# A change to a kernel

A Trainium2 kernel in raw Bass for eight cores. Each change is traced through the code before it is run; then its result is given, and at the end why.

## The inputs

From the reference program:

~~~python
D_MODEL = 1024
BATCH = 16
SEQ = 2048
DEPTH = 1
DEC_BATCH = 128
DEC_SEQ = 8
PAST_LEN = 16384
D_MIX = D_MODEL
D_ATT = D_MIX // 2
D_RET = D_MIX - D_ATT
HEAD_DIM_A = 64
N_HEADS_A = D_ATT // HEAD_DIM_A
N_KV_HEADS_A = 2
GROUP_A = N_HEADS_A // N_KV_HEADS_A
KV_W = N_KV_HEADS_A * HEAD_DIM_A
WINDOW = 128
BLOCK_A = WINDOW
N_HEADS_R = 4
HEAD_DIM_R = D_RET // N_HEADS_R
CHUNK_R = 128
ROPE_BASE = 10000.0
LN_EPS = 1e-5
GN_EPS = 1e-5
DEEPNORM_ALPHA = float((2 * DEPTH) ** 0.25)
DEEPNORM_BETA = float((8 * DEPTH) ** -0.25)
SPLIT_SIZES = (D_ATT, KV_W, KV_W, D_ATT, D_RET, D_RET, D_RET, D_RET)
D_IN = sum(SPLIT_SIZES)
SPLIT_POINTS = [int(s) for s in np.cumsum(SPLIT_SIZES)[:-1]]
def setup_inputs(seed: int = 0) -> dict:
    key = jax.random.key(seed)
    ks = jax.random.split(key, 16)
    nrm = jax.random.normal
    f32 = jnp.float32
    return {
        "x_prompt": nrm(ks[0], (BATCH, SEQ, D_MODEL), f32),
        "x_sample": nrm(ks[1], (DEC_BATCH, DEC_SEQ, D_MODEL), f32),
        "c_prompt": nrm(ks[2], (BATCH, D_MODEL), f32),
        "c_sample": nrm(ks[3], (DEC_BATCH, D_MODEL), f32),
        "cache_k_win": nrm(ks[4], (DEPTH, DEC_BATCH, WINDOW, N_KV_HEADS_A, HEAD_DIM_A), f32),
        "cache_v_win": nrm(ks[5], (DEPTH, DEC_BATCH, WINDOW, N_KV_HEADS_A, HEAD_DIM_A), f32),
        "state_ret": 0.5 * nrm(ks[6], (DEPTH, DEC_BATCH, N_HEADS_R, HEAD_DIM_R, HEAD_DIM_R), f32),
        "w_ada": 0.5 * D_MODEL ** -0.5 * nrm(ks[7], (DEPTH, D_MODEL, 3 * D_MODEL), f32),
        "b_ada": 0.02 * nrm(ks[8], (DEPTH, 3 * D_MODEL), f32),
        "w_in": D_MODEL ** -0.5 * nrm(ks[9], (DEPTH, D_MODEL, D_IN), f32),
        "attn_sinks": 0.5 * nrm(ks[10], (DEPTH, N_HEADS_A), f32),
        "ret_gn_w": 1.0 + 0.02 * nrm(ks[11], (DEPTH, D_RET), f32),
        "w_out": DEEPNORM_BETA * D_MIX ** -0.5 * nrm(ks[12], (DEPTH, D_MIX, D_MODEL), f32),
        "ln_w": 1.0 + 0.02 * nrm(ks[13], (DEPTH, D_MODEL), f32),
        "ln_b": 0.02 * nrm(ks[14], (DEPTH, D_MODEL), f32),
    }
~~~

## The kernel

This version passes the check below. Parts that the changes do not touch are left out, as marked.

~~~python
import math
from contextlib import ExitStack
import numpy as np
import ml_dtypes
import concourse.bass as bass
import concourse.mybir as mybir
from concourse.bass_utils import run_bass_kernel_spmd
F32 = mybir.dt.float32
BF16 = mybir.dt.bfloat16
AF = mybir.ActivationFunctionType
ALU = mybir.AluOpType
P = 128
D = 1024
DIN = 3328
NT = 16
NB = 2
NS = 16
NCORES = 8
PAST = 16384
C_QA, C_K, C_V, C_GA, C_QR, C_KR, C_VR, C_GR = 0, 512, 640, 768, 1280, 1792, 2304, 2816
LN_EPS = 1e-5
GN_EPS = 1e-5
ALPHA = float(2.0 ** 0.25)
GAM = [1.0 - 2.0 ** (-5.0 - h) for h in range(4)]
def _bf(a):
    return np.asarray(a, dtype=np.float32).astype(ml_dtypes.bfloat16)
# ... lines 27 to 32 left out
    def tab(pos):
        ang = (pos.astype(np.float32)[:, None] * inv[None, :]).astype(np.float32)
        cs = np.cos(ang).astype(np.float32)
        sn = np.sin(ang).astype(np.float32)
        return np.concatenate([cs, cs, -sn, sn], axis=1).astype(np.float32)
# ... lines 38 to 65 left out
def build_program():
    nc = bass.Bass("TRN2", target_bir_lowering=False)
    es = ExitStack()
    def din(name, shape, dt=F32):
        return nc.dram_tensor(name, list(shape), dt, kind="ExternalInput").ap()
    def dout(name, shape, dt=F32):
        return nc.dram_tensor(name, list(shape), dt, kind="ExternalOutput").ap()
# ... lines 73 to 106 left out
    def sb(name, shape, dt):
        return es.enter_context(nc.sbuf_tensor(name, list(shape), dt))
# ... lines 109 to 120 left out
    kaT = sb("kaT", [P, 2, 512], BF16)
    qkr = sb("qkr", [P, 8, 128], BF16)
    qkrT = sb("qkrT", [P, 8, 128], BF16)
    ks_b = sb("ks_b", [P, 4, 128], BF16)
    vr_b = sb("vr_b", [P, 4, 128], BF16)
# ... lines 126 to 155 left out
    ps = es.enter_context(nc.psum_tensor("ps", [P, 4096], F32))
    def bank(k, lo=0, hi=512):
        return ps[:, k * 512 + lo:k * 512 + hi]
    def banks(k, n=2):
        return ps[:, k * 512:(k + n) * 512]
    def bankb(k):
        return ps[:, k * 512:(k + 1) * 512].bitcast(BF16)
# ... lines 163 to 178 left out
    NSL = 9
# ... lines 180 to 187 left out
    UNITS = [(0, n) for n in range(NT)] + [None] + [(1, n) for n in range(NT)]
    U = len(UNITS)
    SM = NT
    FIRST = [0, 4, 8, 12, 16, 17, 21, 25, 29]
    CHUNKS = {g: [("q", 0), ("q", 1), ("q", 2), ("q", 3), ("k", 0)] for g in range(9)}
    CHUNKS[4] = [("q", 0), ("k", 0)]
    TSLOT = {15: [(4, 0), (4, 1)], 16: [(5, c) for c in range(5)], 19: [(6, 0), (6, 1)], 20: [(6, 2), (6, 3), (6, 4)]}
# ... lines 195 to 199 left out
    TORDER = [(0, c) for c in range(5)] + [gc for u in sorted(TSLOT) for gc in TSLOT[u]]
    HSLOT = {1: [(1, 0, 8)], 3: [(2, 0, 4)], 4: [(2, 4, 8)], 7: [(3, 0, 4)], 8: [(3, 4, 8)], 15: [(5, 0, 8)], 18: [(6, 0, 8)],
             20: [(7, 0, 4)], 21: [(7, 4, 8)], 24: [(8, 0, 4)], 25: [(8, 4, 8)]}
    S_HSLOT = 12
    S_CHUNK_AT = [3, 6, 8, 11, 13]
    H_DONE = {0: 1}
# ... lines 206 to 208 left out
    T_BEFORE = [5 + sum(len(TSLOT[s]) for s in TSLOT if s < k) for k in range(U + 1)]
    def at(u):
        return u + 1
    def t_at(g, c):
        return TORDER.index((g, c)) + 1
    def group_of(u):
        return max(g for g in range(9) if FIRST[g] <= u)
    def prompts(u):
        return sum(1 for k in range(u + 1) if UNITS[k] is not None)
    def with_prev(u):
        return sum(1 for k in range(u + 1) if UNITS[k] is not None and UNITS[k][1] > 0)
    def carried(u):
        return sum(1 for k in range(u + 1) if UNITS[k] is not None and UNITS[k][1] < NT - 1)
    def first_tile(u):
        return UNITS[u] is not None and UNITS[u][1] == 0
    def last_tile(u):
        return UNITS[u] is not None and UNITS[u][1] == NT - 1
    def h_src(u, kc):
        if u == SM:
            return hTs[:, kc, :]
        g = group_of(u)
        t = u - FIRST[g]
        return hTg[g % 2][:, kc, t * 128:(t + 1) * 128]
    def sem(name):
        return es.enter_context(nc.semaphore(name))
    def sems(names):
        return [sem(n) for n in names.split()]
    d_c0, d_bc, d_c1, d_c2, d_ln, d_xl, d_kc, d_vc, d_out, d_kf, d_vf, d_sp, d_gbc, d_c3, d_mt = sems(
        "d_c0 d_bc d_c1 d_c2 d_ln d_xl d_kc d_vc d_out d_kf d_vf d_sp d_gbc d_c3 d_mt")
    d_wa = [sem("d_wa%d" % k) for k in range(6)]
    d_wi = {k: sem("d_wi_" + k) for k in wsb}
    d_wo = [sem("d_wo%d" % k) for k in range(5)]
    d_x = [sem("d_x%d" % k) for k in range(2)]
    d_tab = [sem("d_tab%d" % k) for k in range(2)]
    d_y = [sem("d_y%d" % k) for k in range(2)]
    d_ss = [sem("d_ss%d" % k) for k in range(NSL)]
    d_so = [sem("d_so%d" % k) for k in range(NSL)]
    (t_cond, t_g18, t_T, t_zqk, t_zvr, t_zg, t_zva, t_sc, t_dS, t_Sc, t_Sp, t_u, t_o, t_mix, t_qkr, t_y,
     t_Sn, t_Scc, t_oT, t_dSs, t_us) = sems(
        "t_cond t_g18 t_T t_zqk t_zvr t_zg t_zva t_sc t_dS t_Sc t_Sp t_u t_o t_mix t_qkr t_y "
        "t_Sn t_Scc t_oT t_dSs t_us")
    (a_ct, a_esink, a_hT, a_T, a_kf, a_vf, a_vr, a_va, a_tg, a_Ec, a_Ep, a_Sbf, a_mixR, a_mixT, a_qkrT, a_on,
     a_En, a_Ecc, a_Sbs, a_oT, a_uT) = sems(
        "a_ct a_esink a_hT a_T a_kf a_vf a_vr a_va a_tg a_Ec a_Ep a_Sbf a_mixR a_mixT a_qkrT a_on "
        "a_En a_Ecc a_Sbs a_oT a_uT")
    (v_scT, v_cond, v_g18, v_gnwf, v_wo, v_hTs, v_P, v_gy, v_lnr, v_Ec, v_Ep, v_S, v_vpe, v_rot, v_gc, v_mixA, v_vpl,
     v_sg, v_lnc, v_En, v_Ecc, v_Snw, v_last, v_step) = sems(
        "v_scT v_cond v_g18 v_gnwf v_wo v_hTs v_P v_gy v_lnr v_Ec v_Ep v_S v_vpe v_rot v_gc v_mixA v_vpl "
        "v_sg v_lnc v_En v_Ecc v_Snw v_last v_step")
    p_ones, p_qk, p_ks, p_rstd, p_rsl, p_vm4, p_yout = sems("p_ones p_qk p_ks p_rstd p_rsl p_vm4 p_yout")
    def pe_program(e):
        def wait_h(g):
            if g == 4:
                e.wait_ge(v_hTs, 1)
            else:
                e.wait_ge(a_hT, H_DONE[g])
        def project(u, bk, key, done):
            w = wsb[key].shape[2]
            if u in FIRST and key == "qr":
                wait_h(FIRST.index(u))
            for kc in range(8):
                ins = e.matmul(bank(bk, 0, w), h_src(u, kc), wsb[key][:, kc, :], start=kc == 0, stop=kc == 7)
            if done is not None:
                ins.then_inc(done, 1)
        def project_T(g, c, bk):
# ... lines 274 to 286 left out
            ins.then_inc(t_T, 1)
        def qk_transposes(u):
            e.wait_ge(p_qk, at(u))
            e.wait_ge(v_rot, at(u))
            for h in range(8):
                ins = e.transpose(bankb(0)[:, h * 128:(h + 1) * 128], qkr[:, h, :], identb[:])
            ins.then_inc(t_qkr, 1)
        def mixed_transposes(u):
            e.wait_ge(v_mixA, at(u))
            e.wait_ge(a_mixR, at(u))
            for c in range(8):
                ins = e.transpose(bankb(4)[:, c * 128:(c + 1) * 128], mixed[:, c * 128:(c + 1) * 128], identb[:])
            ins.then_inc(t_mix, 1)
        def out_half(nh):
            for kc in range(8):
                ins = e.matmul(bank(2 + nh), mixT[:, kc, :], wog[:, kc, nh * 512:(nh + 1) * 512], start=kc == 0, stop=kc == 7)
            return ins
        def out_projection(u):
            e.wait_ge(d_mt, 16 * at(u))
            if u == 0:
                e.wait_ge(d_wo[4], 16)
                e.wait_ge(v_wo, 4)
            out_half(0)
            out_half(1).then_inc(t_y, 1)
        def score_matrix(u):
            e.wait_ge(a_qkrT, at(u))
            if u > 0:
                e.wait_ge(v_gc, u)
            for h in range(4):
                ins = e.matmul(bank(6, h * 128, (h + 1) * 128), qkrT[:, 4 + h, :], qkrT[:, h, :], start=True, stop=True)
            ins.then_inc(t_sc, 1)
        def scores(u, kind, done):
            g = group_of(u)
            k = u if kind == "c" else u - 1
            gk = group_of(k)
            t, tk = u - FIRST[g], k - FIRST[gk]
            for kv in range(2):
                lo, hi = 64 * kv, 64 * kv + 64
                ins = e.matmul(bank(4 + kv), kaT[lo:hi, gk % 2, tk * 128:(tk + 1) * 128],
                               qaT[lo:hi, g % 2, :, t * 128:(t + 1) * 128], start=True, stop=True)
            ins.then_inc(done, 1)
        def chunk_in_seven(u, index):
            todo = TSLOT.get(u, [])
            if index < len(todo):
                if index == 0:
                    e.wait_ge(a_vr, at(u + 1))
                else:
                    e.wait_ge(a_T, t_at(*todo[index]) - 1)
                project_T(*todo[index], 7)
        def chunk_in_four(u):
            todo = TSLOT.get(u, [])
            if len(todo) > 1:
                e.wait_ge(v_mixA, at(u))
                project_T(*todo[1], 4)
        def gate_columns():
            for nh in range(2):
                e.wait_ge(d_wa[4 + nh], 16)
                for kc in range(8):
                    ins = e.matmul(bank(2 + nh)[0:18, :], scT[:, kc, :], stage[2 + nh][:, kc, :], start=kc == 0, stop=kc == 7)
            ins.then_inc(t_g18, 1)
        def attend(u, n):
            e.wait_ge(v_Ec, prompts(u))
            if n > 0:
                e.wait_ge(v_Ep, with_prev(u))
            for kv in range(2):
                for i in range(4):
                    o = bank(4 + kv, i * 65, i * 65 + 65)
                    ins = e.matmul(o, Eb[:, 0, kv * 512 + i * 128:kv * 512 + (i + 1) * 128], va1[:, u % 3, kv, :],
                                   start=True, stop=n == 0)
                    if n > 0:
                        ins = e.matmul(o, Eb[:, 1, kv * 512 + i * 128:kv * 512 + (i + 1) * 128], va1[:, (u - 1) % 3, kv, :],
                                       start=False, stop=True)
            ins.then_inc(t_o, 1)
        e.wait_ge(v_scT, 1)
# ... lines 361 to 369 left out
        for c in range(4):
            project_T(0, c, 4 + c)
        e.wait_ge(d_wi["ka"], 16)
        e.wait_ge(a_T, 1)
        project_T(0, 4, 4)
        e.wait_ge(v_cond, 4)
        e.wait_ge(d_wi["qr"], 16)
        project(0, 0, "qr", None)
        e.wait_ge(d_wi["kr"], 16)
        project(0, 1, "kr", t_zqk)
        e.wait_ge(d_wi["vr"], 16)
        e.wait_ge(a_T, 4)
        project(0, 7, "vr", t_zvr)
        e.wait_ge(d_wi["ga"], 16)
        project(0, 2, "ga", None)
        e.wait_ge(d_wi["gr"], 16)
        project(0, 3, "gr", t_zg)
        e.wait_ge(d_c1, 80)
        qk_transposes(0)
        e.wait_ge(d_wi["va"], 16)
        project(0, 1, "va", t_zva)
        for u in range(U + 1):
            live = u < U
            nxt = u + 1 < U
            if live and u != SM:
                n = UNITS[u][1]
                score_matrix(u)
                e.wait_ge(p_ks, at(u))
                e.wait_ge(a_vr, at(u))
                e.wait_ge(a_T, T_BEFORE[u])
                for h in range(4):
                    ins = e.matmul(bank(7, h * 128, (h + 1) * 128), ks_b[:, h, :], vr_b[:, h, :], start=True, stop=True)
                ins.then_inc(t_dS, 1)
                if u > 0:
                    e.wait_ge(v_mixA, u)
                scores(u, "c", t_Sc)
                if nxt:
                    project(u + 1, 0, "qr", None)
                e.wait_ge(v_P, at(u))
                if n > 0:
                    e.wait_ge(a_Sbf, carried(u - 1))
                for h in range(4):
                    if n > 0:
                        e.matmul(bank(6, h * 128, (h + 1) * 128), qkrT[:, h, :], Sbf[:, h, :], start=True, stop=False)
                    ins = e.matmul(bank(6, h * 128, (h + 1) * 128), Pr[:, h, :], vr_b[:, h, :], start=n == 0, stop=True)
                ins.then_inc(t_u, 1)
                if nxt:
                    e.wait_ge(a_va, at(u))
                    project(u + 1, 1, "kr", t_zqk)
                if n > 0:
                    e.wait_ge(a_Ec, prompts(u))
                    scores(u, "p", t_Sp)
                if u == 1:
                    e.wait_ge(v_sg, at(u))
                    gate_columns()
                if nxt:
                    e.wait_ge(v_S, prompts(u))
                    project(u + 1, 7, "vr", t_zvr)
                e.wait_ge(v_sg, at(u))
                if u == 1:
                    e.wait_ge(v_g18, 1)
                if u == U - 1:
                    e.wait_ge(d_mt, 16 * u)
                    out_half(0)
                    attend(u, n)
                    out_half(1).then_inc(t_y, 1)
                else:
                    if u > 0:
                        out_projection(u - 1)
                    attend(u, n)
                if nxt:
                    chunk_in_seven(u, 0)
                    qk_transposes(u + 1)
                    if u > 0:
                        e.wait_ge(v_gy, u)
                    project(u + 1, 2, "ga", None)
                    project(u + 1, 3, "gr", t_zg)
                    chunk_in_four(u)
                    chunk_in_seven(u, 2)
                    project(u + 1, 1, "va", t_zva)
            elif live:
                score_matrix(u)
                e.wait_ge(v_mixA, u)
                e.wait_ge(a_T, t_at(4, 1))
                for kv in range(2):
                    lo, hi = 64 * kv, 64 * kv + 64
                    ins = e.matmul(bank(4 + kv), kaT[lo:hi, 0, 0:128], qaT[lo:hi, 0, :, 0:128], start=True, stop=True)
                ins.then_inc(t_Sn, 1)
                project(u + 1, 0, "qr", None)
                e.wait_ge(a_va, at(u))
                project(u + 1, 1, "kr", t_zqk)
                e.wait_ge(a_En, 1)
                e.wait_ge(d_kc, 16)
                for s in range(NS):
                    for kv in range(2):
                        lo, hi = 64 * kv, 64 * kv + 64
                        ins = e.matmul(bank(4 + kv, s * 32, s * 32 + 32), kTc[lo:hi, s, :], qaT[lo:hi, 0, :, s * 8:s * 8 + 8],
                                       start=True, stop=True)
                ins.then_inc(t_Scc, 1)
                e.wait_ge(v_sg, at(u))
                out_projection(u - 1)
                e.wait_ge(v_P, at(u))
                e.wait_ge(p_vm4, 1)
                e.wait_ge(p_ks, at(u))
                e.wait_ge(v_gy, u)
                for it in range(16):
                    h, q = divmod(it, 4)
                    if q == 0:
                        e.matmul(bank(6, h * 128, (h + 1) * 128), vr_b[:, h, :], Pr[:, h, :], start=True, stop=False)
                    e.wait_ge(a_Sbs, it + 1)
                    for s in range(4):
                        c0 = h * 128 + (4 * q + s) * 8
                        ins = e.matmul(bank(6, c0, c0 + 8), Sbs[it % 2][:, s, :], qkrT[:, h, (4 * q + s) * 8:(4 * q + s) * 8 + 8],
                                       start=False, stop=q == 3 and s == 3)
                    ins.then_inc(t_us, 1)
                    if it >= 2:
                        e.wait_ge(v_Snw, it - 1)
                    e.matmul(bank(2 + it % 2), ks_b[32 * q:32 * q + 32, h, :],
                             vm4[32 * q:32 * q + 32, h, :, :], start=True, stop=True).then_inc(t_dSs, 1)
                    if it in S_CHUNK_AT:
                        index = S_CHUNK_AT.index(it)
                        e.wait_ge(a_T, t_at(5, index) - 1)
                        project_T(5, index, 7)
                    if it == 5:
                        e.wait_ge(v_En, 1)
                        e.wait_ge(a_Ecc, 1)
                        for kv in range(2):
                            rows = ps[0:65, (4 + kv) * 512:(5 + kv) * 512]
                            e.matmul(rows, va1[:, u % 3, kv, :],
                                     Eb[:, 0, kv * 512:(kv + 1) * 512].rearrange("p (i s j) -> p s i j", i=4, s=16),
                                     start=True, stop=False)
                            if kv == 0:
                                e.wait_ge(v_Ecc, 1)
                                e.wait_ge(d_vc, 16)
                            for s in range(NS):
                                ins = e.matmul(rows[:, s * 32:s * 32 + 32], va1c[:, s, kv, :],
                                               Eb[:, 1, kv * 512 + s * 32:kv * 512 + s * 32 + 32], start=False, stop=s == NS - 1)
                        ins.then_inc(t_oT, 1)
                    if it == 10:
                        e.wait_ge(d_c3, 32)
                        e.wait_ge(a_oT, 1)
                        for kv in range(2):
                            for i in range(4):
                                ins = e.transpose(bank(4 + kv, i * 65, i * 65 + 65),
                                                  oTs[:, kv * 512 + i * 128:kv * 512 + (i + 1) * 128], identf[0:65, 0:65])
                        ins.then_inc(t_o, 1)
                qk_transposes(u + 1)
                e.wait_ge(a_T, t_at(5, 4))
                project(u + 1, 7, "vr", t_zvr)
                e.wait_ge(a_uT, 1)
                for h in range(4):
                    ins = e.transpose(bank(6, h * 128, (h + 1) * 128), uTs[:, h * 128:(h + 1) * 128], identf[:])
                ins.then_inc(t_u, 1)
                e.wait_ge(v_Snw, 16)
                project(u + 1, 2, "ga", None)
                project(u + 1, 3, "gr", t_zg)
                project(u + 1, 1, "va", t_zva)
            else:
                mixed_transposes(u - 1)
                e.wait_ge(a_mixT, 1)
                e.wait_ge(v_gy, u - 1)
                for nh in range(2):
                    out_half(nh).then_inc(t_y, 1)
    def act_program(e):
        def modulate(g, k0, k1):
            b = 0 if g < 4 else 1
            e.wait_ge(d_xl, 16 * (g + 1))
            if g >= 2:
                e.wait_ge(t_zva, at(FIRST[g - 1] - 1))
            if g == 6:
                e.wait_ge(t_o, at(SM))
                e.wait_ge(t_u, at(SM))
            for kc in range(k0, k1):
                ins = e.activation(out=hTg[g % 2][:, kc, :], in_=xTg[:, kc, :], func=AF.Identity,
                                   bias=condT[:, kc, b:b + 1], scale=condT[:, 8 + kc, b:b + 1])
            ins.then_inc(a_hT, 1)
        def evacuate_T(g, c, bk):
            kind, i = CHUNKS[g][c]
            e.wait_ge(t_T, t_at(g, c))
            if g == 4:
                if kind == "q":
                    e.copy(qaT[:, 0, :, 0:128], bank(bk).rearrange("p (i t) -> p i t", i=4)).then_inc(a_T, 1)
                else:
                    e.wait_ge(d_kf, 16)
                    e.copy(kf[:], bank(bk, 0, 128)).then_inc(a_kf, 1)
                    e.copy(kaT[:, 0, 0:128], bank(bk, 0, 128)).then_inc(a_T, 1)
            elif kind == "q":
                e.copy(qaT[:, g % 2, i, :], bank(bk)).then_inc(a_T, 1)
            else:
                if g in (3, 8):
                    if g == 8:
                        e.wait_ge(d_kf, 32)
                    e.copy(kf[:], bank(bk, 384, 512)).then_inc(a_kf, 1)
                e.copy(kaT[:, g % 2, :], bank(bk)).then_inc(a_T, 1)
        def evacuate_vr(u):
            e.wait_ge(t_zvr, at(u))
            e.copy(vr_b[:].rearrange("p h d -> p (h d)"), bank(7)).then_inc(a_vr, 1)
        def evacuate_va(u):
            e.wait_ge(t_zva, at(u))
            if u in (SM - 1, SM, U - 1):
                if u > SM - 1:
                    e.wait_ge(d_vf, 16 if u == SM else 32)
                e.copy(vf[:], bank(1, 0, 128)).then_inc(a_vf, 1)
            if u == 0:
                e.wait_ge(p_ones, 1)
            e.copy(va1[:, u % 3, :, 0:64], bank(1, 0, 128).rearrange("p (h d) -> p h d", h=2)).then_inc(a_va, 1)
        def evacuate_qkrT(u):
            e.wait_ge(t_qkr, at(u))
            e.copy(qkrT[:].rearrange("p a b -> p (a b)"), bankb(0)).then_inc(a_qkrT, 1)
        def tanh_gates(u):
            e.wait_ge(t_zg, at(u))
            if u > 0:
                e.wait_ge(v_sg, u)
            e.activation(out=tg[:], in_=banks(2), func=AF.Tanh, scale=0.5).then_inc(a_tg, 1)
        def scale_groups(u):
            e.wait_ge(v_gc, at(u))
            e.wait_ge(p_rstd, at(u))
            if u > 0:
                e.wait_ge(d_mt, 16 * u)
            for h in range(4):
                ins = e.activation(out=mixed[:, 512 + h * 128:640 + h * 128], in_=rc[:, h, :], func=AF.Copy, scale=rstd[:, h:h + 1])
            ins.then_inc(a_mixR, 1)
        def scale_out(u):
            e.wait_ge(v_lnc, at(u))
            e.wait_ge(p_rsl, at(u))
            e.activation(out=ot[:, u % 2, :], in_=ot[:, u % 2, :], func=AF.Copy, scale=rsl).then_inc(a_on, 1)
        def evacuate_mixT(u):
            e.wait_ge(t_mix, 1)
            e.wait_ge(t_y, u)
            e.copy(mixT[:].rearrange("p a b -> p (a b)"), bankb(4)).then_inc(a_mixT, 1)
        e.wait_ge(d_c0, 16)
        e.activation(out=ctg[:], in_=cT[:], func=AF.Tanh, scale=0.5).then_inc(a_ct, 1)
        e.wait_ge(v_cond, 4)
# ... lines 603 to 606 left out
        tanh_gates(0)
        evacuate_qkrT(0)
        evacuate_va(0)
        e.wait_ge(d_c1, 80)
        e.activation(out=esink[:], in_=esink[:], func=AF.Exp, bias=float(math.log(2.0))).then_inc(a_esink, 1)
        for u in range(U + 2):
# ... lines 613 to 615 left out
            if live and u != SM:
                n = UNITS[u][1]
                e.wait_ge(t_Sc, prompts(u))
                e.activation(out=Eb[:, 0, :], in_=banks(4), func=AF.Exp, scale=0.125).then_inc(a_Ec, 1)
                if u >= 2 and u < U - 1:
                    scale_out(u - 2)
                if n > 0:
                    e.wait_ge(t_Sp, with_prev(u))
                    e.activation(out=Eb[:, 1, :], in_=banks(4), func=AF.Exp, scale=0.125).then_inc(a_Ep, 1)
                if u == U - 1:
                    scale_out(u - 2)
                if n < NT - 1:
                    e.wait_ge(v_S, prompts(u))
                    e.wait_ge(t_u, at(u))
                    e.copy(Sbf[:].rearrange("p h e -> p (h e)"), Sst[:].rearrange("p h e -> p (h e)")).then_inc(a_Sbf, 1)
                if nxt:
                    evacuate_vr(u + 1)
                scale_groups(u)
                for g, k0, k1 in HSLOT.get(u, []):
                    modulate(g, k0, k1)
                if nxt:
                    if todo:
                        evacuate_T(*todo[0], 7)
                    evacuate_qkrT(u + 1)
                    tanh_gates(u + 1)
                    for index, (g, c) in enumerate(todo[1:]):
                        evacuate_T(g, c, 4 if index == 0 else 7)
                    evacuate_va(u + 1)
            elif live:
                e.wait_ge(t_Sn, 1)
                e.activation(out=Eb[:, 0, :], in_=banks(4), func=AF.Exp, scale=0.125).then_inc(a_En, 1)
                scale_out(u - 2)
                for it in range(16):
                    if it == 1:
                        e.wait_ge(t_Scc, 1)
                        e.activation(out=Eb[:, 1, :], in_=banks(4), func=AF.Exp, scale=0.125).then_inc(a_Ecc, 1)
                    e.wait_ge(d_ss[it % NSL], 16 * (it // NSL + 1))
                    if it >= 2:
                        e.wait_ge(t_us, it - 1)
                    e.copy(Sbs[it % 2].rearrange("p s e -> p (s e)"), Ssl[it % NSL]).then_inc(a_Sbs, 1)
                    if it - 2 in S_CHUNK_AT:
                        evacuate_T(5, S_CHUNK_AT.index(it - 2), 7)
                    if it == 7:
                        e.wait_ge(t_oT, 1)
                        for kv in range(2):
                            ins = e.copy(oTs[:, kv * 512:(kv + 1) * 512].rearrange("p (i s j) -> p s i j", i=4, s=16),
                                         ps[0:65, (4 + kv) * 512:(5 + kv) * 512].rearrange("p (s i j) -> p s i j", s=16, i=4))
                        ins.then_inc(a_oT, 1)
                e.wait_ge(t_us, 16)
                e.copy(uTs, bank(6)).then_inc(a_uT, 1)
                evacuate_qkrT(u + 1)
                evacuate_vr(u + 1)
                scale_groups(u)
                tanh_gates(u + 1)
                evacuate_va(u + 1)
            elif u == U:
                evacuate_mixT(u - 1)
                scale_out(u - 2)
    def dve_program(e):
        steps = [0]
        def step(ins):
            ins.then_inc(v_step, 1)
            steps[0] += 1
        def after_steps():
            e.wait_ge(v_step, steps[0])
        def modulate_sample():
            e.wait_ge(d_xl, 16 * 5)
            e.wait_ge(t_zva, at(FIRST[3] - 1))
            x4 = xT[:, 0:1024].rearrange("p (c s j) -> p c s j", c=8, s=16)
            sc4 = condT[:, 8:16, 2:18].unsqueeze(3).broadcast_to([P, 8, 16, 8])
            sh4 = condT[:, 0:8, 2:18].unsqueeze(3).broadcast_to([P, 8, 16, 8])
            step(e.tensor_tensor(x4, x4, sc4, ALU.mult))
            after_steps()
            e.tensor_tensor(hTs.rearrange("p c (s j) -> p c s j", s=16), x4, sh4, ALU.add).then_inc(v_hTs, 1)
        def rotate_cos(u):
            e.wait_ge(t_zqk, at(u))
            e.wait_ge(d_tab[u % 2], 16 * (u // 2 + 1))
            if u > 0:
                e.wait_ge(p_qk, u)
            cc = tabt[:, u % 2, 0:128].unsqueeze(1).broadcast_to([P, 8, 128])
            e.tensor_tensor(rA[:].rearrange("p (h d) -> p h d", h=8), banks(0).rearrange("p (h d) -> p h d", h=8), cc, ALU.mult)
        def rotate_sin(u):
            z4 = banks(0).rearrange("p (h t d) -> p h t d", h=8, t=2)
            b4 = rB[:].rearrange("p (h t d) -> p h t d", h=8, t=2)
            s0 = tabt[:, u % 2, 128:192].unsqueeze(1).broadcast_to([P, 8, 64])
            s1 = tabt[:, u % 2, 192:256].unsqueeze(1).broadcast_to([P, 8, 64])
            e.tensor_tensor(b4[:, :, 0, :], z4[:, :, 1, :], s0, ALU.mult)
            e.tensor_tensor(b4[:, :, 1, :], z4[:, :, 0, :], s1, ALU.mult).then_inc(v_rot, 1)
        def silu_gates(u):
            e.wait_ge(a_tg, at(u))
            if u >= 2:
                e.wait_ge(v_mixA, u - 1)
                e.wait_ge(v_gc, u - 1)
            e.scalar_tensor_tensor(sg[:, u % 2, :], tg[:], 1.0, banks(2), ALU.add, ALU.mult).then_inc(v_sg, 1)
        def group_stats(u):
            e.wait_ge(t_u, at(u))
            for h in range(4):
                step(e.bn_stats(st_gn[:, h * 6:(h + 1) * 6], bank(6, h * 128, (h + 1) * 128)))
# ... lines 714 to 719 left out
            if u > 0:
                e.wait_ge(p_rstd, u)
            eps = smalls[:, 8:12] if u == SM else smalls[:, 0:4]
            e.tensor_tensor(vpe, mv3[:, :, 1], eps, ALU.add).then_inc(v_vpe, 1)
        def group_centre(u):
            e.wait_ge(v_sg, at(u))
            if u > 0:
                e.wait_ge(a_mixR, u)
            for h in range(4):
                ins = e.scalar_tensor_tensor(rc[:, h, :], bank(6, h * 128, (h + 1) * 128), mv_gn[:, 2 * h:2 * h + 1],
                                             sg[:, u % 2, 512 + h * 128:640 + h * 128], ALU.subtract, ALU.mult)
            ins.then_inc(v_gc, 1)
        def gate_out(u):
            e.wait_ge(t_y, at(u))
            if u in (0, SM, SM + 1):
                e.wait_ge(d_gbc, {0: 16, SM: 144, SM + 1: 160}[u])
            if u >= 2:
                e.wait_ge(d_y[u % 2], 16 * (u // 2))
            e.tensor_tensor(ot[:, u % 2, :], banks(2), gbc[:], ALU.mult).then_inc(v_gy, 1)
        def residual(u):
            o = ot[:, u % 2, :]
            e.wait_ge(v_gy, at(u))
            e.wait_ge(d_x[u % 2], 16 * (u // 2 + 1))
            e.scalar_tensor_tensor(o, xt[:, u % 2, :], ALPHA, o, ALU.mult, ALU.add).then_inc(v_lnr, 1)
# ... lines 744 to 756 left out
        def row_centre(u):
            o = ot[:, u % 2, :]
            if u == 0:
                e.wait_ge(d_ln, 32)
            e.scalar_tensor_tensor(o, o, mv_ln[:, 0:1], lnw_bc[:], ALU.subtract, ALU.mult).then_inc(v_lnc, 1)
        def attention_finish(u):
# ... lines 763 to 772 left out
            if u > 0:
                e.wait_ge(d_mt, 16 * u)
            for hd in range(8):
                ins = e.scalar_tensor_tensor(mixed[:, hd * 64:hd * 64 + 64], view[:, hd // 4, hd % 4, 0:64], rden[:, hd:hd + 1],
                                             sg[:, u % 2, hd * 64:hd * 64 + 64], ALU.mult, ALU.mult)
            ins.then_inc(v_mixA, 1)
        def limit(view, lim3, shape, done):
            e.tensor_tensor(view, view, lim3.broadcast_to(shape), ALU.min).then_inc(done, 1)
        def limit_prompt(kind):
            k = 0 if kind == "c" else 1
            limit(Eb[:, k, :].rearrange("p (g q) -> p g q", g=8), lims[:, k * 128:(k + 1) * 128].unsqueeze(1), [P, 8, 128],
                  v_Ec if kind == "c" else v_Ep)
        def retention_weights(u):
            e.wait_ge(t_sc, at(u))
            k = 1 if u == SM else 0
            if u == 0:
                e.wait_ge(d_c1, 80)
            if u == SM:
                e.wait_ge(d_c3, 32)
            e.tensor_tensor(Pr[:].rearrange("p h d -> p (h d)"), bank(6), maskR[:, k, :], ALU.mult).then_inc(v_P, 1)
        def fold_group_weight():
            e.wait_ge(v_gnwf, 1)
            for k in range(4):
                src = ot[:, k, :] if k < 2 else xt[:, k - 2, :]
                e.wait_ge(d_wo[k], 16)
                e.tensor_scalar(wog[:, 4 + k, :], src, gnwf[:, k:k + 1], None, ALU.mult).then_inc(v_wo, 1)
# ... lines 799 to 825 left out
        e.tensor_scalar(scT[:].rearrange("p a b -> p (a b)"), ctg[:], 0.5, None, ALU.mult).then_inc(v_scT, 1)
        e.wait_ge(d_bc, 32)
        step(e.tensor_scalar(bcol[:, 8:16], bcol[:, 8:16], 1.0, None, ALU.add))
        e.tensor_scalar(gnwf[:], gnwf[:], 0.5, None, ALU.mult).then_inc(v_gnwf, 1)
# ... lines 830 to 836 left out
        for u in range(U + 2):
            live = u < U
            nxt = u + 1 < U
            if live and u != SM:
                n = UNITS[u][1]
                retention_weights(u)
# ... lines 843 to 846 left out
                if n == 0:
                    if u > 0:
                        e.wait_ge(d_sp, 16)
                    e.tensor_copy(Sst[:].rearrange("p h e -> p (h e)"), bank(7)).then_inc(v_S, 1)
                else:
# ... lines 852 to 865 left out
                if u == 1:
                    e.wait_ge(t_g18, 1)
                    e.wait_ge(d_c2, 16)
                    e.tensor_tensor(g18[:], ps[0:18, 1024:2048], g18[:], ALU.add).then_inc(v_g18, 1)
                if u == 0:
# ... lines 871 to 914 left out
            if u == S_HSLOT:
                modulate_sample()
    def pool_program(e):
        def affine_bias(u):
            o = ot[:, u % 2, :]
            e.wait_ge(a_on, at(u))
            e.tensor_tensor(o, o, lnb_bc[:], ALU.add).then_inc(p_yout, 1)
        def row_rstd(u):
            e.wait_ge(v_vpl, at(u))
            if u > 0:
                e.wait_ge(a_on, u)
            e.tensor_tensor(rsl, vpl, smalls[:, 16:17], ALU.pow).then_inc(p_rsl, 1)
        def group_rstd(u):
            e.wait_ge(v_vpe, at(u))
            if u > 0:
                e.wait_ge(a_mixR, u)
            e.tensor_tensor(rstd, vpe, smalls[:, 16:20], ALU.pow).then_inc(p_rstd, 1)
        def rotate_add(u):
            e.wait_ge(v_rot, at(u))
            if u > 0:
                e.wait_ge(t_qkr, u)
                e.wait_ge(p_ks, u)
            e.tensor_tensor(qkr[:].rearrange("p h d -> p (h d)"), rA[:], rB[:], ALU.add).then_inc(p_qk, 1)
        def decay_keys(u):
            kdec = smalls[:, 12:16] if u == SM else smalls[:, 4:8]
            e.wait_ge(p_qk, at(u))
            if u > 0:
                if u - 1 == SM:
                    e.wait_ge(t_dSs, 16)
                else:
                    e.wait_ge(t_dS, prompts(u - 1))
            e.tensor_tensor(ks_b[:], qkr[:, 4:8, :], kdec.unsqueeze(2).broadcast_to([P, 4, 128]), ALU.mult).then_inc(p_ks, 1)
        def spread_values():
            e.wait_ge(a_hT, H_DONE[5])
            e.wait_ge(a_vr, at(SM))
            e.tensor_tensor(vm4, vr_b[:].unsqueeze(2).broadcast_to([P, 4, 4, 128]),
                            smalls[:, 20:24].unsqueeze(1).unsqueeze(3).broadcast_to([P, 4, 4, 128]), ALU.mult).then_inc(p_vm4, 1)
        for g in range(4):
            e.dma_start(out=stage[g], in_=wada[g]).then_inc(d_wa[g], 16)
        e.memset(va1[:, :, :, 64:65], 2.0).then_inc(p_ones, 1)
        for k in ("q", "ka", "qr", "kr", "vr", "ga", "gr", "va"):
# ... lines 956 to 959 left out
        for g in range(4, 6):
            e.dma_start(out=stage[g - 2], in_=wada[g]).then_inc(d_wa[g], 16)
        e.wait_ge(d_c1, 80)
        rotate_add(0)
        decay_keys(0)
        for u in range(U + 2):
            live = u < U
            nxt = u + 1 < U
            if u == SM:
                spread_values()
                affine_bias(u - 2)
# ... lines 971 to 987 left out
            if u == 2:
                e.wait_ge(t_g18, 1)
                e.memset(va1c[:, :, :, 64:65], 2.0).then_inc(p_ones, 1)
                e.dma_start(out=kTc, in_=ckT).then_inc(d_kc, 16)
                e.wait_ge(p_ones, 2)
                e.dma_start(out=va1c[:, :, :, 0:64], in_=cvN.rearrange("k s (h d) -> k s h d", h=2)).then_inc(d_vc, 16)
    def sp_program(e):
        def load_xT(g):
            if g == 5:
                e.wait_ge(v_hTs, 1)
            elif g > 0:
                e.wait_ge(a_hT, H_DONE[g - 1])
            if g == 4:
                e.dma_start(out=xT[:, 0:1024], in_=d_xsT).then_inc(d_xl, 16)
            else:
                e.dma_start(out=xT[:], in_=d_xT[g if g < 4 else g - 1]).then_inc(d_xl, 16)
        def load_x(u):
            if u >= 2:
                e.wait_ge(v_lnr, u - 1)
            src = xs if u == SM else xp[UNITS[u][0], UNITS[u][1] * 128:(UNITS[u][1] + 1) * 128, :]
            e.dma_start(out=xt[:, u % 2, :], in_=src).then_inc(d_x[u % 2], 16)
        def load_tab(u):
            if u >= 2:
                e.wait_ge(v_rot, u - 1)
            e.dma_start(out=tabt[:, u % 2, :], in_=d_tabs[NT if u == SM else UNITS[u][1]]).then_inc(d_tab[u % 2], 16)
        def store_y(u):
            dst = ys if u == SM else yp[UNITS[u][0], UNITS[u][1] * 128:(UNITS[u][1] + 1) * 128, :]
            e.wait_ge(p_yout, at(u))
            e.dma_start(out=dst, in_=ot[:, u % 2, :]).then_inc(d_y[u % 2], 16)
        def load_gate(k):
            if k == 0:
                e.wait_ge(v_g18, 1)
                src = g18[0:1, :].unsqueeze(1).broadcast_to([1, 128, D])
            elif k == 1:
                e.wait_ge(v_gy, SM)
                for j in range(8):
                    e.dma_start(out=gbc[j:128:8, :], in_=g18[2:18, :]).then_inc(d_gbc, 16)
                return
            else:
                e.wait_ge(v_gy, SM + 1)
                src = g18[1:2, :].unsqueeze(1).broadcast_to([1, 128, D])
            e.dma_start(out=gbc[:], in_=src).then_inc(d_gbc, 16)
        def turn_mixed(u):
            e.wait_ge(v_mixA, at(u))
            e.wait_ge(a_mixR, at(u))
            if u > 0:
                e.wait_ge(t_y, u)
            e.dma_start(out=mixT[:], in_=mixed[:], transpose=True).then_inc(d_mt, 16)
        def load_state(it):
            if it >= NSL:
                e.wait_ge(d_so[it % NSL], 16)
            elif it >= 4:
                e.wait_ge(a_hT, H_DONE[5])
            e.dma_start(out=Ssl[it % NSL], in_=srT[:, it, :]).then_inc(d_ss[it % NSL], 16)
        e.dma_start(out=cT[:], in_=d_cT).then_inc(d_c0, 16)
        e.dma_start(out=bcol[:], in_=d_bcol).then_inc(d_bc, 16)
        e.dma_start(out=gnwf[:], in_=d_gnwc).then_inc(d_bc, 16)
        load_xT(0)
        e.dma_start(out=smalls[:], in_=d_smalls).then_inc(d_c1, 16)
        e.dma_start(out=identb[:], in_=d_identb).then_inc(d_c1, 16)
        e.dma_start(out=lims[:], in_=d_lims).then_inc(d_c1, 16)
        e.dma_start(out=esink[:], in_=sinks.partition_broadcast(128)).then_inc(d_c1, 16)
        e.dma_start(out=maskR[:, 0, :], in_=d_maskR[0]).then_inc(d_c1, 16)
        load_tab(0)
        load_tab(1)
        e.wait_ge(d_wi["gr"], 16)
        for k in range(4):
            dst = ot[:, k, :] if k < 2 else xt[:, k - 2, :]
            e.dma_start(out=dst, in_=wout[512 + k * 128:640 + k * 128, :]).then_inc(d_wo[k], 16)
        e.dma_start(out=g18[:], in_=d_bgate.partition_broadcast(18)).then_inc(d_c2, 16)
        load_xT(1)
        e.wait_ge(v_wo, 4)
        load_x(0)
        e.dma_start(out=lnw_bc[:], in_=lnw.partition_broadcast(128)).then_inc(d_ln, 16)
        e.dma_start(out=lnb_bc[:], in_=lnb.partition_broadcast(128)).then_inc(d_ln, 16)
        for u in range(U + 2):
            live = u < U
            if u + 2 < U and live:
                load_tab(u + 2)
            if u == SM:
                for it in range(4, NSL):
                    load_state(it)
            if u == 1:
                load_gate(0)
            if u == 3:
                e.dma_start(out=identf[:], in_=d_identf).then_inc(d_c3, 16)
                e.dma_start(out=maskR[:, 1, :], in_=d_maskR[1]).then_inc(d_c3, 16)
                e.dma_start(out=kold, in_=ckT[:, :, 8:128]).then_inc(d_out, 16)
                e.dma_start(out=vold, in_=cvN[8:128]).then_inc(d_out, 16)
            if u == U + 1:
                for nh in range(2):
                    e.wait_ge(v_last, nh + 1)
                    e.dma_start(out=yp[1, (NT - 1) * 128:NT * 128, nh * 512:(nh + 1) * 512],
                                in_=ot[:, (U - 1) % 2, nh * 512:(nh + 1) * 512]).then_inc(d_y[(U - 1) % 2], 16)
            elif u >= 2:
                store_y(u - 2)
            if live and u != SM and u < U - 1:
                turn_mixed(u)
            if u == SM:
                load_gate(1)
                for it in range(16):
                    if it == 6:
                        load_x(u + 1)
                    e.wait_ge(v_Snw, it + 1)
                    e.dma_start(out=srs[:, it, :], in_=Ssl[it % NSL]).then_inc(d_so[it % NSL], 16)
                    if 1 <= it <= 16 - NSL:
                        load_state(it - 1 + NSL)
                for k in range(NSL):
                    e.wait_ge(d_so[k], 32 if k + NSL < 16 else 16)
                turn_mixed(u)
                load_xT(6)
            elif u + 1 < U:
                if u == SM + 1:
                    load_gate(2)
                load_x(u + 1)
            if u == 11:
                e.wait_ge(a_kf, 1)
                e.dma_start(out=kwp[0], in_=kf[:]).then_inc(d_kf, 16)
            if u == 13:
                for it in range(4):
                    load_state(it)
            if u == SM - 2:
                e.wait_ge(a_vf, 1)
                e.dma_start(out=vwp[0], in_=vf[:]).then_inc(d_vf, 16)
            if u == SM - 1:
                e.wait_ge(a_kf, 2)
                e.dma_start(out=knew, in_=kf[:]).then_inc(d_kf, 16)
                e.wait_ge(a_vf, 2)
                e.dma_start(out=vnew, in_=vf[:]).then_inc(d_vf, 16)
                e.wait_ge(v_S, prompts(u))
                e.dma_start(out=srp[0], in_=Sst[:].rearrange("p h e -> p (h e)")).then_inc(d_sp, 16)
            if u == S_HSLOT:
                load_xT(5)
# ... lines 1121 to 1123 left out
            if u == U - 2:
                e.wait_ge(a_kf, 3)
                e.dma_start(out=kwp[1], in_=kf[:]).then_inc(d_kf, 16)
                e.wait_ge(a_vf, 3)
                e.dma_start(out=vwp[1], in_=vf[:]).then_inc(d_vf, 16)
            if u == U - 1:
                e.wait_ge(v_S, prompts(u))
                e.dma_start(out=srp[1], in_=Sst[:].rearrange("p h e -> p (h e)")).then_inc(d_sp, 16)
        e.wait_ge(d_out, 32)
        for k in range(NSL):
            e.wait_ge(d_so[k], 32 if k + NSL < 16 else 16)
        e.wait_ge(d_kf, 48)
        e.wait_ge(d_vf, 48)
        e.wait_ge(d_sp, 32)
        e.wait_ge(d_y[0], 16 * 18)
        e.wait_ge(d_y[1], 16 * 16)
    with nc.Block() as block:
        @block.tensor
        def _(e):
            pe_program(e)
        @block.scalar
        def _(e):
            act_program(e)
        @block.vector
        def _(e):
            dve_program(e)
        @block.gpsimd
        def _(e):
            pool_program(e)
        @block.sync
        def _(e):
            sp_program(e)
    es.close()
    return nc
_CACHE = {}
def _get_program():
    if "nc" not in _CACHE:
        _CACHE["nc"] = build_program()
    return _CACHE["nc"]
# ... lines 1163 to 1165 left out
    def by_partition(a):
        return f(a.reshape(8, 128, a.shape[1]).transpose(1, 0, 2))
# ... lines 1168 to 1201 left out
def kernel(**inputs):
    nc = _get_program()
    in_maps = make_in_maps(**inputs)
    res = run_bass_kernel_spmd(nc, in_maps, core_ids=list(range(NCORES)))
    return gather([res.results[c] for c in range(NCORES)])
# ... lines 1207 to 1225 left out
~~~

## The check

Each version is built for the chip and then run in the instruction-level simulator with its race detector on. The run must end, and the outputs must be finite and agree with the reference within bounds. A version can fail by a data race, a semaphore race, a deadlock, NaN or inf, wrong values, a read of memory that it has not written, or a refusal by the build. The simulator fills memory that was never written with NaN and refuses most reads of bytes that still belong to an earlier tile.

## Change 1, to the kernel above

~~~diff
--- before.py
+++ after.py
@@ -233,8 +233,8 @@
         return es.enter_context(nc.semaphore(name))
     def sems(names):
         return [sem(n) for n in names.split()]
-    d_c0, d_bc, d_c1, d_c2, d_ln, d_xl, d_kc, d_vc, d_out, d_kf, d_vf, d_sp, d_gbc, d_c3, d_mt = sems(
-        "d_c0 d_bc d_c1 d_c2 d_ln d_xl d_kc d_vc d_out d_kf d_vf d_sp d_gbc d_c3 d_mt")
+    d_c0, d_bc, d_c1, d_c2, d_ln, d_xl, d_kc, d_vc, d_out, d_kf, d_vf, d_sp, d_gbc, d_c3, d_mt, d_qt = sems(
+        "d_c0 d_bc d_c1 d_c2 d_ln d_xl d_kc d_vc d_out d_kf d_vf d_sp d_gbc d_c3 d_mt d_qt")
     d_wa = [sem("d_wa%d" % k) for k in range(6)]
     d_wi = {k: sem("d_wi_" + k) for k in wsb}
     d_wo = [sem("d_wo%d" % k) for k in range(5)]
@@ -309,8 +309,10 @@
             out_half(0)
             out_half(1).then_inc(t_y, 1)
         def score_matrix(u):
-            e.wait_ge(a_qkrT, at(u))
-            if u > 0:
+            if u == 0:
+                e.wait_ge(a_qkrT, 1)
+            else:
+                e.wait_ge(d_qt, 16 * u)
                 e.wait_ge(v_gc, u)
             for h in range(4):
                 ins = e.matmul(bank(6, h * 128, (h + 1) * 128), qkrT[:, 4 + h, :], qkrT[:, h, :], start=True, stop=True)
@@ -387,6 +389,7 @@
         e.wait_ge(d_c1, 80)
         qk_transposes(0)
         e.wait_ge(d_wi["va"], 16)
+        e.wait_ge(v_rot, 1)
         project(0, 1, "va", t_zva)
         for u in range(U + 1):
             live = u < U
@@ -404,6 +407,7 @@
                     e.wait_ge(v_mixA, u)
                 scores(u, "c", t_Sc)
                 if nxt:
+                    e.wait_ge(v_rot, at(u))
                     project(u + 1, 0, "qr", None)
                 e.wait_ge(v_P, at(u))
                 if n > 0:
@@ -439,13 +443,13 @@
                     attend(u, n)
                 if nxt:
                     chunk_in_seven(u, 0)
-                    qk_transposes(u + 1)
                     if u > 0:
                         e.wait_ge(v_gy, u)
                     project(u + 1, 2, "ga", None)
                     project(u + 1, 3, "gr", t_zg)
                     chunk_in_four(u)
                     chunk_in_seven(u, 2)
+                    e.wait_ge(v_rot, at(u + 1))
                     project(u + 1, 1, "va", t_zva)
             elif live:
                 score_matrix(u)
@@ -455,6 +459,7 @@
                     lo, hi = 64 * kv, 64 * kv + 64
                     ins = e.matmul(bank(4 + kv), kaT[lo:hi, 0, 0:128], qaT[lo:hi, 0, :, 0:128], start=True, stop=True)
                 ins.then_inc(t_Sn, 1)
+                e.wait_ge(v_rot, at(u))
                 project(u + 1, 0, "qr", None)
                 e.wait_ge(a_va, at(u))
                 project(u + 1, 1, "kr", t_zqk)
@@ -513,7 +518,6 @@
                                 ins = e.transpose(bank(4 + kv, i * 65, i * 65 + 65),
                                                   oTs[:, kv * 512 + i * 128:kv * 512 + (i + 1) * 128], identf[0:65, 0:65])
                         ins.then_inc(t_o, 1)
-                qk_transposes(u + 1)
                 e.wait_ge(a_T, t_at(5, 4))
                 project(u + 1, 7, "vr", t_zvr)
                 e.wait_ge(a_uT, 1)
@@ -523,6 +527,7 @@
                 e.wait_ge(v_Snw, 16)
                 project(u + 1, 2, "ga", None)
                 project(u + 1, 3, "gr", t_zg)
+                e.wait_ge(v_rot, at(u + 1))
                 project(u + 1, 1, "va", t_zva)
             else:
                 mixed_transposes(u - 1)
@@ -636,7 +641,6 @@
                 if nxt:
                     if todo:
                         evacuate_T(*todo[0], 7)
-                    evacuate_qkrT(u + 1)
                     tanh_gates(u + 1)
                     for index, (g, c) in enumerate(todo[1:]):
                         evacuate_T(g, c, 4 if index == 0 else 7)
@@ -663,7 +667,6 @@
                         ins.then_inc(a_oT, 1)
                 e.wait_ge(t_us, 16)
                 e.copy(uTs, bank(6)).then_inc(a_uT, 1)
-                evacuate_qkrT(u + 1)
                 evacuate_vr(u + 1)
                 scale_groups(u)
                 tanh_gates(u + 1)
@@ -932,7 +935,9 @@
         def rotate_add(u):
             e.wait_ge(v_rot, at(u))
             if u > 0:
-                e.wait_ge(t_qkr, u)
+                e.wait_ge(t_qkr, 1)
+                if u > 1:
+                    e.wait_ge(d_qt, 16 * (u - 1))
                 e.wait_ge(p_ks, u)
             e.tensor_tensor(qkr[:].rearrange("p h d -> p (h d)"), rA[:], rB[:], ALU.add).then_inc(p_qk, 1)
         def decay_keys(u):
@@ -1027,6 +1032,12 @@
                 e.wait_ge(v_gy, SM + 1)
                 src = g18[1:2, :].unsqueeze(1).broadcast_to([1, 128, D])
             e.dma_start(out=gbc[:], in_=src).then_inc(d_gbc, 16)
+        def turn_heads(u):
+            e.wait_ge(p_qk, at(u))
+            if u - 1 == SM:
+                e.wait_ge(t_us, 16)
+            e.wait_ge(t_u, u)
+            e.dma_start(out=qkrT[:], in_=qkr[:].rearrange("p h d -> p (h d)"), transpose=True).then_inc(d_qt, 16)
         def turn_mixed(u):
             e.wait_ge(v_mixA, at(u))
             e.wait_ge(a_mixR, at(u))
@@ -1082,6 +1093,7 @@
             elif u >= 2:
                 store_y(u - 2)
             if live and u != SM and u < U - 1:
+                turn_heads(u + 1)
                 turn_mixed(u)
             if u == SM:
                 load_gate(1)
@@ -1094,6 +1106,7 @@
                         load_state(it - 1 + NSL)
                 for k in range(NSL):
                     e.wait_ge(d_so[k], 32 if k + NSL < 16 else 16)
+                turn_heads(u + 1)
                 turn_mixed(u)
                 load_xT(6)
             elif u + 1 < U:
~~~

### Trace

1. The diff, hunk by hunk.
- New semaphore `d_qt`.
- `score_matrix(u)`: `a_qkrT` only for u = 0, otherwise `d_qt >= 16*u`; `v_gc` stays.
- Prologue: `v_rot >= 1` before "va" into bank 1.
- Prompt branch: `v_rot >= at(u)` before "qr" into bank 0; `qk_transposes(u+1)` removed; `v_rot >= at(u+1)` before "va".
- Sample branch: the same three edits.
- ACT: both `evacuate_qkrT(u + 1)` calls removed; `evacuate_qkrT(0)` stays.
- Pool `rotate_add`: `t_qkr >= 1`, plus `d_qt >= 16*(u-1)` for u > 1.
- SP: new `turn_heads(u)`, a transposing DMA from `qkr` to `qkrT`, called as `turn_heads(u + 1)` before `turn_mixed(u)` in both branches.

2. Partly left out are act_program, attention_finish, group_stats, row_stats, pool_program and sp_program; nothing below rests on a guess about those lines.

3. Is the new DMA legal and does it give the same layout? `qkr` is [128, 8, 128] BF16, flattened to [128, 1024]; `qkrT` is [128, 8, 128]. The Trainium skill's DMA page asks for a hardware-DGE queue, a 2-byte dtype, a multiple of 16 partitions, an SBUF destination and 32-byte alignment. SP, BF16, 128 partitions and SBUF hold. Both tensors are 2 KiB per partition; their base addresses depend on unprinted allocations and cannot be computed here, and alignment is not checked further. For layout, `turn_mixed` sends `mixed` [128, 1024] to `mixT`, read as `mixT[:, kc, :]` with features on partitions. The final `mixed_transposes` produces that same layout on the PE. Block h of `qkr` therefore becomes `qkrT[:, h, :]`, as the old PE transpose made it.

4. Can two transposing streams overlap? The DMA page warns that transposes on different descriptor streams corrupt each other. Both `turn_heads` and `turn_mixed` are issued by SP, which that page counts as one stream, and no other printed line transposes by DMA. Closed.

5. Counts of `d_qt`. SP trips 0 to 15 issue heads 1 to 16, trip 16 (SM) issues head 17, trips 17 to 31 issue heads 18 to 32. U is 33, so `u < U - 1` stops at 31. Unit 1 waits 16, unit 16 waits 256, unit 32 waits 512 = 32*16. Every count is reachable and exact.

6. Can increments of two DMAs mix in `d_qt`? `turn_heads(u)` waits `p_qk >= u+1`, hence `rotate_add(u)`, which for u > 1 waits `d_qt >= 16*(u-1)`. Head 2 cannot be issued before head 1 has delivered 16, nor head 32 before 496. At most one is in flight, so no semaphore race.

7. Overwrite of `qkr`. `rotate_add(1)` waits `t_qkr >= 1`, the sole remaining PE transpose set. `rotate_add(2)` waits `d_qt` 16, the read by head 1; `rotate_add(17)` waits 256, the read by head 16. `p_ks >= u` covers the `decay_keys` read. Both readers are covered.

8. Overwrite of `qkrT`. `turn_heads(u)` waits `t_u >= u`, counting units 0 to u-1. In a prompt unit with n > 0 the last reader is the `Sbf` matmul, before the `t_u` increment, and with n = 0 it is `score_matrix`; matmuls complete in program order by the skill's TensorE page, so `score_matrix` is covered as well. In SM the readers end at `t_us` 16, and the `uTs` transposes that raise `t_u` to 17 come later. The ACT copy for unit 0 is ordered through `a_qkrT`, PE and `t_u`. No early overwrite.

9. Bank 0. Does "qr" for u+1 overwrite data DVE still reads? `rotate_cos` and `rotate_sin` read banks 0 and 1, and `v_rot` rides on the last DVE op. PE waits `v_rot >= at(u)` before "qr" in both branches. In unit 0 the bank also held PE transposes read by ACT; `score_matrix(0)` waits `a_qkrT` 1 first. Later units put no transposes there. Closed.

10. Bank 1. "kr" of u+1 waits `a_va >= at(u)`; "va" now waits `v_rot >= at(u+1)` explicitly, replacing the wait inside the removed transposes. In the prologue `qk_transposes(0)` had already waited it.

11. Waits that left with removed blocks. PE lost `p_qk >= at(u+1)`; the following "ga" and "gr" use banks 2 and 3, guarded by `v_sg` and `v_gy >= u`, and by `v_Snw` 16 in SM. ACT lost `t_qkr >= at(u+1)`; the next ops wait `t_zg`, or `t_zvr` in SM, which PE raises later than the old transposes. PE lost the later `a_qkrT` values: bank 7 keeps `a_vr` and `a_T >= T_BEFORE[u]`, bank 4 the latter, bank 6 keeps `v_gc`. In SM bank 7 is covered by `a_T` and, through `p_vm4`, by `a_vr`. Pool lost rising `t_qkr`; `decay_keys` still has `t_dS` or `t_dSs`.

12. Does SP's new place cause a cycle? Trip u now waits `p_qk(u+1)` and `t_u(u+1)` before `turn_mixed(u)`. `p_qk` for unit u+1 needs rotation, `t_zqk`, and a table loaded in an earlier trip. The "kr" projection sits in PE's unit u, which needs `d_qt` 16*u and `d_mt` 16*u from trip u-1. Could DVE or Pool reach this rotation only after something fed by `turn_mixed(u)`? `mixT` of unit u is consumed by PE in unit u+1, while the old program required `v_rot(u+1)` and `p_qk(u+1)` inside PE's unit u. Its hidden engine order, unchanged, therefore already allowed rotation before that consumption.

13. Loads following `turn_heads` in SP. `load_x(u+1)` feeds `residual(u+1)`, later. `load_gate(2)` in trip 17 feeds `gate_out(17)`, after unit 18's projection. `load_xT(6)` in trip 16 feeds modulation in slot 18. `kf` and `vf` stores come in trips 11, 14 and 15, ahead of the evacuations that wait for them. Modulation sits after the `scale_groups` that `turn_mixed` always required, and its printed slots precede the projection using the group by a unit or more.

14. SM in detail. Trip 16 finishes state stores, waits all `d_so`, then head 17 waits `p_qk` 18, `t_us` 16, `t_u` 17. PE reaches `uTs` through `a_uT`, which ACT gives after `t_us` 16. None of these waits on head 17; only `score_matrix(17)` does. State reloads are issued inside the loop before that. No cycle.

15. Final unit: trip 32 calls no `turn_heads`, and `score_matrix(32)` has head 32 from trip 31. PE's wait for 512 means no transfer remains unfinished at the end.

16. Weighing: the riskiest access is the DMA write of `qkrT` against PE reads of the previous unit, closed by `e.wait_ge(t_u, u)`; its partner, the `qkr` overwrite, is closed by `d_qt >= 16*(u-1)`. The remaining doubt is hidden engine order and alignment. The expected result is a pass.

Verdict before the run: it passes the check (chance of passing: 88 in 100).

### Result

The version passed the check. It also gave the right result on a Trainium2 chip.

## Why change 1 passed

A near version failed with a data race:

~~~text
PsumBankConflict: PSUM bank conflict (core 0): PE WRITE(ps) and the earlier DVE READ(ps) both use PSUM bank 1, partitions 0-31, and nothing orders them: the earlier instruction is DVE instruction #31 and engine PE is only synchronized with DVE instructions through #15.
Prior Instruction I-5712 : DVE TensorTensor out=[dt.float32@rB_set+64:[[1024, 128], [128, 8], [1, 64]]] in=[dt.float32@ps_set:[[4096, 128], [128, 8], [1, 64]], dt.float32@tabt_set+448:[[512, 128], [0, 8], [1, 64]]] op=AluOpType.mult  update:S[v_rot]++1
[cut]
~~~

From that version to this one:

~~~diff
--- before.py
+++ after.py
@@ -390,4 +390,5 @@
         qk_transposes(0)
         e.wait_ge(d_wi["va"], 16)
+        e.wait_ge(v_rot, 1)
         project(0, 1, "va", t_zva)
         for u in range(U + 1):
@@ -449,4 +450,5 @@
                     chunk_in_four(u)
                     chunk_in_seven(u, 2)
+                    e.wait_ge(v_rot, at(u + 1))
                     project(u + 1, 1, "va", t_zva)
             elif live:
@@ -526,4 +528,5 @@
                 project(u + 1, 2, "ga", None)
                 project(u + 1, 3, "gr", t_zg)
+                e.wait_ge(v_rot, at(u + 1))
                 project(u + 1, 1, "va", t_zva)
             else:
~~~

The easiest break is PSUM bank 1. "kr" for unit u+1 lands there, `rotate_sin` reads it through `banks(0)`, and "va" for the same unit then overwrites it. In the passing kernel `qk_transposes(u + 1)` stood between them on PE and carried `e.wait_ge(v_rot, at(u))` for its own unit. The change removes that call, so PE needs the wait by itself: `e.wait_ge(v_rot, at(u + 1))` before `project(u + 1, 1, "va", t_zva)`.

The near version lacks that line and reports exactly this conflict: a PE write to bank 1 against DVE #31, with PE synchronized only through #15. The operand `tabt_set+448` is slot 1 plus 192, so an odd unit's second `rotate_sin` operation, the one that raises `v_rot`. The PE instruction is cut, but the added waits stand only before "va", so it is the "va" of that odd unit, likely unit 1, written in trip 0.

The deciding rule comes from the message and from the Trainium skill's PSUM page: two engines must not touch one bank and quadrant unordered. The other new hazards also close: `d_qt >= 16*(u-1)` guards `qkr`, `e.wait_ge(t_u, u)` guards `qkrT`, and every printed transposing DMA is issued by SP. The chip run of this version was right; the near version on a chip is not run.

The trace in hindsight. The forecast was right. Step 10 decided it: it found that the explicit wait replaces the one inside the removed transposes. Step 14 is false in "only score_matrix(17) does": `rotate_add(18)` also waits for head 17, through `d_qt >= 272`; this makes no cycle, since neither wait precedes the issue of head 17. Step 2 is false as well: `pe_program` and the rest of `dve_program` are also partly left out, and step 12 does rest on an inference about lines that are not printed. Step 16 put the `qkrT` write first, while the near run broke at bank 1. Step 12 rested on left-out engine order, and step 3 left the alignment of `qkr` and `qkrT` open; the pass and the right chip result settle both for this version.

To carry over. When a PE block is removed because a DMA takes over its work, list the waits inside it and check each later PE write to a PSUM bank that another engine still reads. Here the lost `v_rot` wait had also protected bank 1 from "va".
